# A change to a kernel

A Trainium2 kernel in raw Bass. Each change is traced through the code before it is run; then its result is given, and at the end why.

## The inputs

From the reference program:

~~~python
D_MODEL = 1024
BATCH = 1
SEQ = 256
DEPTH = 2
GRID_W = 64
NA_HEADS = 8
NA_HEAD_DIM = 64
NA_WIDTH = NA_HEADS * NA_HEAD_DIM
NA_ROWS = 8
NA_COLS = 16
Q_BLOCK_COLS = 16
KEY_BAND_COLS = Q_BLOCK_COLS + NA_COLS
N_COL_BLOCKS = GRID_W // Q_BLOCK_COLS
F_GROUPS = 4
F_GROUP_DIM = 128
F_WIDTH = F_GROUPS * F_GROUP_DIM
IN_COLS = 3 * NA_WIDTH + F_WIDTH + 2 * D_MODEL
D_FF = 2816
RMS_EPS = 1e-6
HEAD_DIM = 64
ROT_DIM = HEAD_DIM // 4
ROPE_THETA = 500000.0
NORM_EPS = 1e-6
Q_BLOCK = 128
SB_HEADS = 4
NSA_HEADS = 8
NSA_GROUPS = 2
NSA_HPG = NSA_HEADS // NSA_GROUPS
NSA_CMP_LEN = 32
NSA_CMP_STRIDE = 16
NSA_CMP_HIDDEN = 2 * HEAD_DIM
NSA_SEL_LEN = 64
NSA_SEL_N = 16
NSA_WINDOW = 512
NSA_FORCED_SCORE = 1.0e4
DSA_HEADS = 4
DSA_IDX_HEADS = 8
DSA_IDX_DIM = 32
DSA_IDX_ROT = DSA_IDX_DIM // 4
DSA_TOPK = 256
SB_W = SB_HEADS * HEAD_DIM
NSA_QW = NSA_HEADS * HEAD_DIM
NSA_KVW = NSA_GROUPS * HEAD_DIM
DSA_QW = DSA_HEADS * HEAD_DIM
D_IN = sum(IN_WIDTHS)
def setup_inputs(seed=0):
    out = dict(first_inputs(seed))
    for name, value in second_inputs(seed + 1).items():
        if name != "x":
            out[name + "_2"] = value
    return out
def setup_inputs(seed=0):
    import zlib
    import numpy as np
    out = dict(_drawn_inputs(seed))
    spreads = {}
    factors = {'ffn1_norm_2': 3.031,
     'nsa_q_norm_2': 8.0,
     'nsa_k_norm_2': 8.0,
     'dsa_q_norm_2': 8.0,
     'dsa_k_norm_2': 8.0,
     'ffn2_norm_2': 4.496}
    for name, (base, spread) in spreads.items():
        noise = np.random.default_rng([zlib.crc32(name.encode()), seed]).standard_normal(out[name].shape)
        drawn = base * np.exp(spread * noise) if base else spread * noise
        out[name] = jnp.asarray(drawn.astype(out[name].dtype))
    for name, factor in factors.items():
        out[name] = (out[name] * factor).astype(out[name].dtype)
    return out
~~~

## The kernel

This version passes the check below. Parts that the changes do not touch are left out, as marked.

~~~python
from contextlib import ExitStack
import numpy as np
from concourse import mybir
F32 = mybir.dt.float32
F32R = mybir.dt.float32r
ACT = mybir.ActivationFunctionType
ALU = mybir.AluOpType
AX = mybir.AxisListType
P = 128
D = 1024
KD = D // P
T = 256
# ... lines 13 to 17 left out
CH = 1024
SLOT = 3 * CH
# ... lines 20 to 25 left out
GRID_W, NA_ROWS, NA_COLS = 64, 8, 16
SCALE = DH ** -0.5
PAIRS = NA_HEADS // 2
MIX1_SLOTS = 16
SB_HEADS, NSA_HEADS, NSA_GROUPS, DSA_HEADS = 4, 8, 2, 4
IDX_HEADS, IDX_DIM, TOPK = 8, 32, 64
CMP_LEN, CMP_STRIDE = 32, 16
NCMP = T // CMP_STRIDE - CMP_LEN // CMP_STRIDE + 1
CB = 16
MIX2_SLOTS = 22
LOOP_SLOT = 12
class Stream:
    def __init__(self, nc, sb, sem, dram):
        self.nc, self.dram = nc, dram
        self.raw = [sb("w_raw_front", [P, 2, 2 * CH], F32), sb("w_raw_back", [P, 2, CH], F32)]
        self.hi = [sb("w_hi_front", [P, 2, 2 * CH], F32R), sb("w_hi_back", [P, 2, CH], F32R)]
        self.lo = [sb("w_lo_front", [P, 2, 2 * CH], F32R), sb("w_lo_back", [P, 2, CH], F32R)]
        self.loaded = [[sem(f"w_{part}_loaded{i}") for i in range(2)] for part in ("front", "back")]
        self.hi_done = [sem("w_front_hi"), sem("w_back_hi")]
        self.split = [sem("w_front_split"), sem("w_back_split")]
        self.used = [sem("w_front_used"), sem("w_back_used")]
    def load(self, sp, part, slot, parity):
        sp.wait_ge(self.split[part], slot + 1)
        at = slice(0, 2 * CH) if part == 0 else slice(2 * CH, SLOT)
        sp.dma_start(self.raw[part][:, parity], self.dram[slot][:, at]).then_inc(
            self.loaded[part][parity], 16)
    def load_slots(self, sp, first, count):
        with sp.Fori(0, count // 2) as i:
            for k in range(2):
                self.load(sp, 0, first + 2 * i + k + 1, 1 - k)
                self.load(sp, 1, first + 2 * i + k, k)
    def load_back_first(self, sp, first, count):
        with sp.Fori(0, count // 2) as i:
            for k in range(2):
                self.load(sp, 1, first + 2 * i + k, k)
                self.load(sp, 0, first + 2 * i + k + 1, 1 - k)
# ... lines 62 to 73 stand in the diff
            act.wait_ge(came, 16)
        else:
            act.wait_ge(self.loaded[0][parity], 8 * (base + slot - parity) + 16)
        act.wait_ge(self.used[0], (base + slot) * 2 + 2)
        at = slice(c * CH, (c + 1) * CH)
        self.nc.scalar.copy(self.hi[0][:, parity, at], self.raw[0][:, parity, at]).then_inc(done, 1)
    def feed(self, act, base, slot):
        self.round_hi(act, 0, base, slot + 1)
        self.round_hi(act, 1, base, slot)
    def rest(self, eng, part, slot, parity):
        eng.wait_ge(self.hi_done[part], slot + 1)
        eng.wait_ge(self.split[part], slot + 2)
        eng.tensor_tensor(
            self.lo[part][:, parity], self.raw[part][:, parity],
            self.hi[part][:, parity].bitcast(F32), ALU.subtract).then_inc(self.split[part], 1)
    def rest_half(self, eng, slot, parity, c, came, count, done):
        eng.wait_ge(came, count)
        eng.wait_ge(self.split[0], slot + 2)
        at = slice(c * CH, (c + 1) * CH)
        eng.tensor_tensor(
            self.lo[0][:, parity, at], self.raw[0][:, parity, at],
            self.hi[0][:, parity, at].bitcast(F32), ALU.subtract).then_inc(done, 1)
    def first_load(self, sp, piece, came):
        at = slice(piece * HALF, (piece + 1) * HALF)
        sp.dma_start(self.raw[0][:, 0, at], self.dram[0][:, at]).then_inc(came, 16)
    def second_load(self, sp, c, came):
        at = slice(c * CH, (c + 1) * CH)
        sp.dma_start(self.raw[0][:, 1, at], self.dram[1][:, at]).then_inc(came, 16)
    def first_hi(self, act, piece, came, done):
        act.wait_ge(came, 16)
        at = slice(piece * HALF, (piece + 1) * HALF)
        self.nc.scalar.copy(self.hi[0][:, 0, at], self.raw[0][:, 0, at]).then_inc(done, 1)
    def first_lo(self, dve, piece, came, count, done):
        dve.wait_ge(came, count)
        at = slice(piece * HALF, (piece + 1) * HALF)
        dve.tensor_tensor(
            self.lo[0][:, 0, at], self.raw[0][:, 0, at],
            self.hi[0][:, 0, at].bitcast(F32), ALU.subtract).then_inc(done, 1)
    def split_pair(self, dve, base, slot):
        self.rest(dve, 0, base + slot + 1, (slot + 1) % 2)
        self.rest(dve, 1, base + slot, slot % 2)
    def chunk(self, pe, base, slot, c):
        part = c // 2
        if c != 1:
            pe.wait_ge(self.split[part], base + slot + 3)
        return self.parts(slot, c)
    def parts(self, slot, c):
# ... lines 121 to 126 stand in the diff
        if c == 2:
            eng.wait_ge(self.used[1], base + slot + 3)
        else:
            eng.wait_ge(self.used[0], (base + slot) * 2 + 4 + c + 1)
class State:
    pass
def masked_scores(nc, out, neg_max, scores, bias, scale):
    return nc.vector.tensor_tensor_reduce(out, scores, bias, scale, 3.0e38, ALU.add, ALU.min,
                                          neg_max)
class Marks:
    def __init__(self, sem, prefix, totals):
        self.sem = {name: sem(prefix + name) for name in totals}
        self.totals = totals
        self.made = {name: 0 for name in totals}
    def inc(self, instruction, name):
        self.made[name] += 1
        instruction.then_inc(self.sem[name], 1)
    def need(self, eng, layer, name, k):
        eng.wait_ge(self.sem[name], layer * self.totals[name] + k)
    def after(self, eng, name):
        eng.wait_ge(self.sem[name], self.made[name])
    def check(self):
        assert all(self.made[n] == LAYERS * self.totals[n] for n in self.totals), {
            n: (self.made[n], self.totals[n]) for n in self.totals
            if self.made[n] != LAYERS * self.totals[n]}
def product(nc, out, a, b, start, stop):
    (ah, al), (bh, bl) = a, b
    nc.tensor.matmul(out, ah, bl, start=start, stop=False)
    nc.tensor.matmul(out, al, bh, start=False, stop=False)
    return nc.tensor.matmul(out, ah, bh, start=False, stop=stop)
def shared_state(nc, sb, ps, sem):
    s = State()
    s.nc = nc
    s.x = sb("x", [P, KD, T], F32)
    s.squares = sb("squares", [P, KD // 2, 2 * T], F32)
    s.eps = sb("eps", [P, 1], F32)
# ... lines 163 to 182 left out
    s.py = [ps(f"ps_y{i}", [P, HALF], F32) for i in range(4)]
    s.pa = [ps(f"ps_aux{i}", [P, HALF], F32) for i in range(2)]
# ... lines 185 to 214 left out
    at = (c0 % 2) * T
# ... lines 216 to 258 left out
def lead_scalar(s, w, base, slot0, n):
# ... lines 260 to 262 left out
    if n in HALF_AT:
        w.round_half(act, base, slot0 + 1, 0, s.half_hi)
        w.round_half(act, base, slot0 + 1, 1, w.hi_done[0])
        w.round_hi(act, 1, base, slot0)
# ... lines 267 to 276 left out
def first_scalar(s, w):
# ... lines 278 to 293 left out
    w.first_hi(act, 3, w.loaded[0][0], w.hi_done[0])
# ... lines 295 to 299 left out
    w.round_half(act, 0, 1, 1, w.hi_done[0])
    root(s, 0)
def residual(s, w, n, j, came):
    base, slot, c, factor = came
# ... lines 304 to 318 left out
    def low(k):
        dve.wait_ge(s.xh_ready, KD * n + k + 1)
        nc.vector.scalar_tensor_tensor(s.xl[:, k], s.x[:, k], g[:, k:k + 1],
                                       s.xh[:, k].bitcast(F32), ALU.mult, ALU.subtract).then_inc(
            s.xl_ready, 1)
# ... lines 324 to 334 left out
def first_enter(s, w):
    nc, dve = s.nc, s.nc.vector
    g = s.gains[0]
    def low(k):
        dve.wait_ge(s.xh_ready, k + 1)
        nc.vector.scalar_tensor_tensor(s.xl[:, k], s.x[:, k], g[:, k:k + 1],
                                       s.xh[:, k].bitcast(F32), ALU.mult, ALU.subtract).then_inc(
            s.xl_ready, 1)
# ... lines 343 to 357 left out
    w.first_lo(nc.vector, 3, w.hi_done[0], 1, w.split[0])
# ... lines 359 to 406 left out
        last = s.nc.tensor.matmul(
            bank[:, i * P:(i + 1) * P],
            s.rcol[:, first + i:first + i + 1].to_broadcast([P, P]), s.ident[:])
# ... lines 410 to 418 left out
def by_both(s, bank, part, k):
    nc = s.nc
    hi, lo = part
    cols = slice(k * P, (k + 1) * P)
# ... lines 423 to 427 left out
    last = nc.tensor.matmul(bank[:, 0:T], lo[:, cols], s.xh[:, k], start=False, stop=False)
    if k > 0:
        last = by_hi()
    return last
def by_high(s, bank, part, k):
    nc = s.nc
    hi, lo = part
    cols = slice(k * P, (k + 1) * P)
# ... lines 436 to 440 left out
def ffn_up(s, w, base, slot):
    pe = s.nc.tensor
    gate, bank = w.parts(slot, 0), s.pj[slot % 2]
    pe.wait_ge(w.hi_done[0], base + slot + 1)
# ... lines 445 to 447 left out
    pe.wait_ge(w.split[0], base + slot + 3)
    for k in range(KD):
        last = s.nc.tensor.matmul(bank[:, 0:T], gate[1][:, k * P:(k + 1) * P], s.xh[:, k],
                                  start=False, stop=k == KD - 1)
    w.taken(last, 0)
    part, bank = w.parts(slot, 1), s.pa[slot % 2]
    for k in range(KD):
        last = by_both(s, bank, part, k)
    w.taken(last, 1)
def ffn_first(s, w, base, slot0, n):
    pe = s.nc.tensor
    gate0, up0 = w.chunk(pe, base, slot0, 0), w.chunk(pe, base, slot0, 1)
    gate1, up1 = w.parts(slot0 + 1, 0), w.parts(slot0 + 1, 1)
# ... lines 461 to 463 left out
        for bank, part in three:
# ... lines 465 to 469 left out
        for bank, part in three:
# ... lines 471 to 473 left out
    for k in range(2, KD):
# ... lines 475 to 477 left out
        last = by_both(s, s.pj[1], gate1, k)
        if k == KD - 1:
            w.taken(last_gate, 0)
            w.taken(last_up, 1)
            w.taken(last, 0)
# ... lines 483 to 486 left out
        elif k == KD - 2:
            mean_squares(s, n)
    pe.wait_ge(w.split[0], base + slot0 + 4)
    for k in range(KD):
        last = by_both(s, s.pa[1], up1, k)
# ... lines 492 to 495 left out
    w.taken(last, 1)
WARM = 14
def ffn_start(s, w):
    pe = s.nc.tensor
    gate0, up0 = w.parts(0, 0), w.parts(0, 1)
    gate1, up1 = w.parts(1, 0), w.parts(1, 1)
# ... lines 502 to 504 left out
    def low(bank, part, k):
        return s.nc.tensor.matmul(bank[:, 0:T], part[1][:, k * P:(k + 1) * P], s.xh[:, k],
                                  start=False, stop=k == KD - 1)
# ... lines 508 to 523 left out
    for pair in (4, 6):
# ... lines 525 to 527 left out
        pe.wait_ge(w.split[0], 3)
        for k in (pair, pair + 1):
            last_up = by_both(s, s.pa[0], up0, k)
    w.taken(last_gate, 0)
    w.taken(last_up, 1)
# ... lines 533 to 537 left out
        last = low(s.pj[1], gate1, k)
    w.taken(last, 0)
    mean_squares(s, 0)
    pe.wait_ge(w.hi_done[0], 2)
# ... lines 542 to 545 left out
    pe.wait_ge(w.split[0], 4)
    for k in range(KD):
        last = low(s.pa[1], up1, k)
    w.taken(last, 1)
def ffn_down(s, w, base, slot, h_count, stop=False):
    nc, pe = s.nc, s.nc.tensor
    hi, lo = w.chunk(pe, base, slot, 2)
    pe.wait_ge(s.h_ready, h_count)
    par = slot % 2
    for c in range(KD):
        cols = slice(c * P, (c + 1) * P)
        last = product(nc, y_region(s, c, c + 1), (hi[:, cols], lo[:, cols]),
                       (s.hh[:, par], s.hl[:, par]), False, stop and c % 2 == 1)
        if stop and c % 2 == 1 and c < KD - 1:
            last.then_inc(s.y_bank, 1)
    w.taken(last, 2)
FIRST_DOWN = (0, 1, 4, 5, 6, 7, 2, 3)
def ffn_first_down(s, w, base, slot, h_count, n):
    nc, pe = s.nc, s.nc.tensor
    hi, lo = w.parts(slot, 2)
    par, rows = slot % 2, spread_count(n)
    pe.wait_ge(w.hi_done[1], base + slot + 1)
# ... lines 568 to 579 left out
    pe.wait_ge(w.split[1], base + slot + 3)
    for c in FIRST_DOWN:
        last = nc.tensor.matmul(y_region(s, c, c + 1), lo[:, c * P:(c + 1) * P], s.hh[:, par],
                                start=False, stop=False)
    w.taken(last, 2)
# ... lines 585 to 596 left out
def ffn_scalar(s, w, base, slot0, n, f):
# ... lines 598 to 601 left out
        at = s.act[:, slot % 2]
# ... lines 603 to 609 left out
    if n == 0:
        w.round_hi(act, 1, base, slot0)
    silu(0, slot0)
    w.round_hi(act, 0, base, slot0 + 2)
    if n == X2:
        first_norm_rows(s, n)
    w.round_hi(act, 1, base, slot0 + 1)
# ... lines 617 to 621 left out
def ffn_vector(s, w, base, slot0, n, f, came):
# ... lines 623 to 665 left out
    if n == 0:
# ... lines 667 to 669 left out
        w.rest_half(nc.vector, 1, 1, 1, w.hi_done[0], 2, w.split[0])
        inverse(s, n)
    else:
        slot1 = base + slot0 + 1
        w.rest_half(nc.vector, slot1, 1, 0, s.half_hi, HALF_AT[n] + 1, s.half_split)
        def second_half():
            w.rest_half(nc.vector, slot1, 1, 1, w.hi_done[0], slot1 + 1, w.split[0])
# ... lines 677 to 714 left out
def normed_vector(s, mark, g, n, between=None):
    nc, dve = s.nc, s.nc.vector
    dve.wait_ge(s.rbc_ready, spread_count(n))
    def scale(p):
        if p >= 2:
            mark.after(dve, "xn_ready")
# ... lines 721 to 725 left out
    def low(p):
        dve.wait_ge(mark.sem["xn_hi"], mark.made["xn_ready"] + 1)
        mark.inc(nc.vector.tensor_tensor(s.nl[:, 2 * p:2 * p + 2], s.scaled[p % 2][:],
                                         s.nh[:, 2 * p:2 * p + 2].bitcast(F32), ALU.subtract),
                 "xn_ready")
# ... lines 731 to 753 left out
def mix1_state(sb, s):
# ... lines 755 to 773 left out
    m.sum = sb("m1_exp_sum", [P, 2, 2], F32)
# ... lines 775 to 778 left out
def project(s, w, base, slot0, q, out, xn=None, between=None):
    nc, pe = s.nc, s.nc.tensor
    slot, c = slot0 + q // 3, q % 3
    hi, lo = w.parts(slot, c)
    if c != 1:
        pe.wait_ge(w.hi_done[c // 2], base + slot + 1)
# ... lines 785 to 788 left out
        part = hi[:, k * P:(k + 1) * P]
# ... lines 790 to 793 left out
    if c != 1:
        pe.wait_ge(w.split[c // 2], base + slot + 3)
    for k in range(KD):
        last = nc.tensor.matmul(out, lo[:, k * P:(k + 1) * P], s.nh[:, k], start=False,
                                stop=k == KD - 1)
    w.taken(last, c)
def wide_part(s, w, base, slot0, q0, j, banks, xh, xl, n=None):
    q = q0 + j
    hi, lo = w.chunk(s.nc.tensor, base, slot0 + q // 3, q % 3)
    for kk in range(2):
        k, cols = 2 * j + kk, slice(kk * HALF, (kk + 1) * HALF)
        if n is not None:
            wait_x(s, n, k)
        for i in range(TT):
            toks = slice(i * P, (i + 1) * P)
            last = product(s.nc, banks[i][:], (xh[:, k, toks], xl[:, k, toks]),
                           (hi[:, cols], lo[:, cols]), k == 0, k == KD - 1)
    w.taken(last, q % 3)
def project_wide(s, w, base, slot0, q0, banks, xn=None):
# ... lines 813 to 818 left out
def project_out(s, merged_hi, merged_lo, w, base, slot0, q0, mark, layer):
    pe = s.nc.tensor
    for k in O_ORDER:
        q = q0 + k
        hi, lo = w.chunk(pe, base, slot0 + q // 3, q % 3)
        mark.need(pe, layer, "m_ready", k + 1)
        for c in range(KD):
            cols = slice(c * P, (c + 1) * P)
# ... lines 827 to 831 left out
        w.taken(last, q % 3)
def mix1_tensor(s, m, mark, w, base, slot0, n, layer):
# ... lines 834 to 844 left out
    for j in range(8):
        if j >= 6:
            need("k_ready", j - 5)
        elif j >= 2:
# ... lines 849 to 870 left out
    def scores(job):
# ... lines 872 to 874 left out
        for e in range(2):
            rows = slice(e * DH, (e + 1) * DH)
# ... lines 877 to 893 left out
    def values(job):
# ... lines 895 to 898 left out
        elif job == 0:
# ... lines 900 to 907 left out
    def branch(c, j):
        q = Q_Y + c
        hi, lo = w.chunk(pe, base, slot0 + q // 3, q % 3)
        h_, l_ = ((m.oh, m.ol), (m.fh, m.fl))[j]
        for k in range(PAIRS):
            if c == 0 and j == 0:
                need("o_ready", TT * (k + 1))
            cols = slice((j * PAIRS + k) * P, (j * PAIRS + k + 1) * P)
            last = product(nc, s.pj[c % 2][:, j * T:(j + 1) * T], (hi[:, cols], lo[:, cols]),
                           (h_[:, k], l_[:, k]), k == 0, k == PAIRS - 1)
        if j == 0:
            w.taken(last, q % 3)
# ... lines 920 to 943 left out
def mix1_scalar(s, m, mark, w, base, slot0, n, layer):
# ... lines 945 to 958 left out
    w.round_hi(act, 1, base, slot0 + 2)
    normed_scalar(s, mark, layer, 0, 2)
    w.round_hi(act, 0, base, slot0 + 3)
# ... lines 962 to 989 left out
    for job in range(JOBS1 + 1):
# ... lines 991 to 997 left out
        if job == JOBS1 - 1:
            w.round_hi(act, 1, base, slot0 + 11)
        if job < JOBS1:
# ... lines 1001 to 1003 left out
            for e in range(2):
                mark.inc(nc.scalar.activation(m.sc[:, b, e], m.sc[:, b, e], ACT.Exp, scale=-1.0,
                                              bias=m.nmax[:, b, e:e + 1],
                                              accum_out=m.sum[:, b, e:e + 1]), "exp_ready")
        if job == JOBS1 - 1:
            sigmoid(0)
    w.round_hi(act, 0, base, slot0 + 12)
    sigmoid(1)
    for c in range(KD):
# ... lines 1013 to 1016 left out
        if c in MERGE1_CASTS:
            part, slot = MERGE1_CASTS[c]
            w.round_hi(act, part, base, slot0 + slot)
    w.round_hi(act, 1, base, slot0 + 15)
    w.round_hi(act, 0, base, slot0 + 16)
def mix1_vector(s, m, mark, w, base, slot0, n, layer):
# ... lines 1023 to 1025 left out
    def split(slot):
# ... lines 1027 to 1038 left out
    for j in range(PAIRS):
# ... lines 1040 to 1043 left out
        if j % 3 == 0:
            split(3 + j // 3)
    split(5)
# ... lines 1047 to 1053 left out
    for job in range(JOBS1 + 2):
        b = job % 2
        if job < JOBS1:
# ... lines 1057 to 1064 left out
            if job in SPLIT_JOBS1:
                split(6 + SPLIT_JOBS1.index(job))
        if job == JOBS1 + 1:
            w.rest(nc.vector, 1, base + slot0 + 11, 1)
        if job >= 2:
            done, i = job - 1, (job - 2) % TT
            need("pv_done", done)
            toks = slice(i * P, (i + 1) * P)
# ... lines 1073 to 1077 left out
        if job < JOBS1:
            need("exp_ready", 2 * job + 2)
            mark.inc(nc.vector.reciprocal(m.inv[:, b], m.sum[:, b]), "inv_sum")
            need("inv_sum", job + 1)
            for e in range(2):
                last = nc.vector.tensor_scalar(m.sc[:, b, e], m.sc[:, b, e], m.inv[:, b, e:e + 1],
                                               None, ALU.mult)
            mark.inc(last, "probs_ready")
    def low(part, slot):
        w.rest(nc.vector, part, base + slot0 + slot, slot % 2)
    def gated(c):
        q, b = Q_Y + c, c % 2
        need("sigmoid_ready", 2 * c + 2)
        w.wait_taken(dve, base, slot0 + q // 3, q % 3)
        mark.inc(nc.vector.tensor_tensor(m.gy[:, b].rearrange("p j t -> p (j t)"),
                                         m.gate[:, c].rearrange("p j t -> p (j t)"),
                                         s.pj[b][:], ALU.mult), "gated")
    def summed(c):
        need("gated", c + 1)
        mark.inc(nc.vector.tensor_tensor(m.m[:, c % 2], m.gy[:, c % 2, 0], m.gy[:, c % 2, 1],
                                         ALU.add), "summed")
    def merged_low(c):
        need("m_hi", c + 1)
        mark.inc(nc.vector.tensor_tensor(s.nl[:, c], m.m[:, c % 2], s.nh[:, c].bitcast(F32),
                                         ALU.subtract), "m_ready")
    for c in range(KD):
        gated(c)
        if c >= 1:
            merged_low(c - 1)
        summed(c)
        for part, slot in MERGE1_LOWS.get(c, ()):
            low(part, slot)
    low(0, 15)
    merged_low(KD - 1)
    low(1, 14)
    low(1, 15)
    low(0, 16)
def move_on(eng, sem, count, by):
    eng.wait_ge(sem, count)
    eng.sem_inc(sem, by)
GATES = 3 * KD
# ... lines 1119 to 1124 stand in the diff
ZN_W = ZN_NVW + NSA_GROUPS * DH
ZI_IK, ZI_IW, ZI_GATE, ZI_NVS, ZI_DK = 256, 288, 296, 320, 448
NQ_W, ROT = NSA_HEADS * DH, DH // 4
KD_AT = (NSA_HEADS + DSA_HEADS) * DH
NKV = 2 * NSA_GROUPS + 1
SBW = T + P
REPLACED = -3.0e38
NSA_JOBS = [(p, i, br) for p in range(NSA_HEADS // 2) for i in range(TT) for br in (1, 2)]
DSA_JOBS = [(p, i, 3) for p in range(DSA_HEADS // 2) for i in range(TT)]
JOBS = NSA_JOBS + DSA_JOBS
GROUPS = [(p, i) for p in range((NSA_HEADS + DSA_HEADS) // 2) for i in range(TT)]
def job_group(job):
    p, i, br = JOBS[job]
    return (p + (NSA_HEADS // 2 if br == 3 else 0)) * TT + i
VALUES_AT = {(job | 1) + 2 if job < len(JOBS) - 2 else len(JOBS): job for job in range(0, len(JOBS), 2)}
LAST_STEP = len(JOBS)
def score_bank(s, job, e):
    pair = ((s.py[0], s.py[1]), (s.py[3], s.pa[1]))[job % 2]
    return pair[0][:, e * P:(e + 1) * P] if JOBS[job][1] == 0 else pair[e][:, 0:T]
def out_bank(s, job):
    return s.pa[job // (len(JOBS) - 2)]
GATE_AT = dict(zip(list(range(18)) + [19, 20], range(4, GATES)))
TURN_LAG = 2
MERGE2_CASTS = {0: (1, 18), 1: (0, 19), 3: (1, 19), 4: (0, 20), 5: (1, 20), 6: (0, 21), 7: (1, 21)}
MERGE2_LOWS = {2: ((1, 18),), 3: ((0, 19),), 6: ((1, 19), (0, 20))}
MERGED_LOWS = {1: 0, 2: 1, 5: 2, 7: 3}
PCT_AT = 2
SORTED = 2
BACK_AT = {1: 10, **{step + 2: P2_GATE[g] // 3 + 1 for step, g in GATE_AT.items()
                     if P2_GATE[g] % 3 == 2}}
FRONT_AT = {step + 1: slot + 1 for step, slot in BACK_AT.items()}
MIX2_TOTALS = dict(
    sk_ready=2, wide_ready=10, z_done=4, zm_ready=4, abs_ready=4, e_ready=4,
    l_ready=4, sp_ready=4, d_done=4, dm_ready=4, w_ready=4, osb_done=2, osb_hi=2, osb_ready=2,
    xg_done=1, xb_ready=1, gate_ready=24, hid_ready=2,
    part_ready=1, sum_done=1, silu_exp=1, cmp2_done=1, kc_raw=1, square_ready=4, ms_ready=2, root_ready=2, vec_step=64,
# ... lines 1161 to 1168 left out
def mix2_state(sb, s):
# ... lines 1170 to 1190 left out
    m.xb = over[:, 9 * T:9 * T + CH].rearrange("p (a o g c) -> p a o g c", a=2, o=16, g=2)
# ... lines 1192 to 1202 left out
    m.kcbd = sb("m2_kc_block", [P, NSA_GROUPS, 2, CB], F32)
    m.gate = ([s.squares[:].rearrange("p i d -> p (i d)")[:, g * T:] for g in range(8)]
             + [s.over[:].rearrange("p k j t -> p (k j t)")[:, g * T:] for g in range(16)])
    m.part = s.act[:, 0]
    m.sig = s.act[:, 1, 0:2 * NSA_GROUPS * CB]
    m.fold = sb("m2_fold", [P, 2 * CB], F32)
    m.hidk = sb("m2_hidden_k", [P, NSA_GROUPS * CB], F32)
    m.hidv = sb("m2_hidden_v", [P, NSA_GROUPS, 4, CB], F32)
    m.kc = sb("m2_kc", [2 * CB, DH], F32)
    m.kcs = sb("m2_kc_square", [2 * CB, DH], F32)
    m.kc2 = sb("m2_kc_twice", [2 * CB, 2, DH], F32)
    m.stat = sb("m2_stats", [P, 4, TT * NG], F32)
    m.kstat = sb("m2_kc_stats", [2 * CB, 4], F32)
    m.turn = [m.qT[:, j] for j in range(4)]
    m.turn_kc = [s.act[0:2 * CB, 1, j * DH:(j + 1) * DH] for j in range(4)]
# ... lines 1218 to 1224 left out
    m.cs = sk[:, 1].rearrange("p (i h c) -> p i h c", i=TT, c=CB)
    m.cmx = sb("m2_cmp_max", [P, 2, TT * NSA_HEADS], F32)
    m.nmax = sb("m2_neg_max", [P, 2, 2], F32)
    m.sum = sb("m2_exp_sum", [P, 2, 2], F32)
# ... lines 1229 to 1235 left out
    m.cmask = sb("m2_cmp_mask", [P, TT, CB], F32)
# ... lines 1237 to 1239 left out
    m.ropec = sb("m2_rope_cmp", [2 * CB, 2, 8], F32)
    return m
def mix2_tensor(s, m, mark, w, base, slot0, n, layer):
# ... lines 1243 to 1253 left out
    def sb_scores(h0):
# ... lines 1255 to 1258 left out
        for h in (h0, h0 + 1):
            rows, bank = slice((h % 2) * DH, (h % 2 + 1) * DH), s.pj[h % 2]
            nc.tensor.matmul(bank[:, 0:T], m.sk[rows, h // 2, 0:P], m.sq[rows, h // 2], start=True,
                             stop=False)
        for h in (h0, h0 + 1):
            rows, bank = slice((h % 2) * DH, (h % 2 + 1) * DH), s.pj[h % 2]
# ... lines 1265 to 1273 left out
    def sb_out(pair):
        for h in (2 * pair, 2 * pair + 1):
            need("w_ready", h + 1)
            rows, cols = slice((h % 2) * DH, (h % 2 + 1) * DH), slice(h * DH, (h + 1) * DH)
# ... lines 1278 to 1282 left out
    def raw_part(part, k, out):
        hi, lo = part
        cols = slice(k * P, (k + 1) * P)
        return product(nc, out[:, 0:T], (hi[:, cols], lo[:, cols]), (s.xh[:, k], s.xl[:, k]),
                       k == 0, k == KD - 1)
    q0, q1 = w.chunk(pe, base, slot0, 0), w.chunk(pe, base, slot0, 1)
    k1 = w.parts(slot0 + 1, 0)
    for k in range(KD):
# ... lines 1291 to 1296 left out
        if k == KD - 1:
            w.taken(last_q0, 0)
            w.taken(last_q1, 1)
            w.taken(last_k1, 0)
        if k == KD - 2:
            mean_squares(s, n)
    k0 = w.chunk(pe, base, slot0, 2)
    for k in range(KD):
        last = raw_part(k0, k, s.pa[0])
        if k == 2:
            spread_rows(s, n)
    w.taken(last, 2)
    pe.wait_ge(s.zeroed, 1)
    pe.wait_ge(w.split[0], base + slot0 + 4)
    pe.wait_ge(s.rbc_ready, spread_count(n))
    for j in range(KD // 2):
        wide_part(s, w, base, slot0, P2_WIDE, j, s.py, s.xh, s.xl)
    sb_scores(0)
    project_wide(s, w, base, slot0, P2_WIDE + 4, s.py[2:4], (mark, layer))
    for h in (0, 1):
        sb_tails(h)
    need("wide_ready", 2)
    for a in range(2):
        for g in range(NSA_GROUPS):
            at = T + (a * NSA_GROUPS + g) * DH
            for i in range(TT):
                for e in range(2):
                    col = (a * NSA_GROUPS + g) * P + i * DH
                    last = nc.tensor.matmul(s.pa[1][e * DH:(e + 1) * DH, col:col + DH],
                                            m.zv[:, i, at:at + DH], s.ident[:, e::2])
    mark.inc(last, "xg_done")
    project_wide(s, w, base, slot0, P2_WIDE + 8, s.py[0:2])
    sb_out(0)
    sb_scores(2)
    need("wide_ready", 4)
    project_wide(s, w, base, slot0, P2_WIDE + 12, s.py[2:4])
    for h in (2, 3):
        sb_tails(h)
# ... lines 1335 to 1352 stand in the diff
        for i in range(TT):
            last = nc.tensor.transpose(s.pa[0][:, cq * T + i * P:cq * T + (i + 1) * P],
                                       m.zi[:, i, cq * P:(cq + 1) * P], s.ident[:])
    mark.inc(last, "iqT_done")
    need("iqd_ready", 1)
    need("dm_ready", 3)
    for i in range(TT):
        last = nc.tensor.transpose(s.pj[0][:, i * P:(i + 1) * P],
                                   m.ikdup[:, i].rearrange("p e d -> p (e d)"), s.ident[:])
    mark.inc(last, "ikT_done")
    def fold():
        need("part_ready", 1)
        pe.wait_ge(s.fold_made, 1)
        for a in range(2):
            last = nc.tensor.matmul(s.pa[1][:, a * 2 * CB:(a + 1) * 2 * CB], m.part[:, a * P:(a + 1) * P],
                                    m.fold[:])
        mark.inc(last, "sum_done")
    need("wide_ready", 6)
    width = ZN_W - NORM_W
    for j in range(2):
        q = P2_REST + j
        hi, lo = w.chunk(pe, base, slot0 + q // 3, q % 3)
        for kk in range(4):
            k, cols = 4 * j + kk, slice(kk * width, (kk + 1) * width)
            for i in range(TT):
                toks = slice(i * P, (i + 1) * P)
                last = product(nc, s.py[i][:, 0:width], (s.nh[:, k, toks], s.nl[:, k, toks]),
                               (hi[:, cols], lo[:, cols]), k == 0, k == KD - 1)
        w.taken(last, q % 3)
        if j == 0:
            fold()
    need("iqT_ready", 1)
    sb_out(1)
    need("hid_ready", 2)
    w2 = m.par[:, NORM_W + DH:NORM_W + 3 * DH]
    nc.tensor.matmul(s.pa[1][0:2 * CB, 0:DH], m.hidk[:], w2[:, 0:DH])
    mark.inc(nc.tensor.matmul(s.pa[1][:, DH:2 * DH], m.hidv[:].rearrange("p g r c -> p (g r c)"),
                              w2[:, DH:2 * DH]), "cmp2_done")
    def index(i):
        kw = (i + 1) * P
        for cq in range(2):
            for e in range(4):
                rows = slice(e * IDX_DIM, (e + 1) * IDX_DIM)
# ... lines 1396 to 1407 left out
    mark.inc(nc.tensor.transpose(s.pa[1][:, 0:2 * CB], m.kc2[:].rearrange("c e d -> c (e d)"),
                                 s.ident[0:2 * CB, 0:2 * CB]), "kcT_done")
# ... lines 1410 to 1438 left out
    for i in range(TT):
        for p in range(NSA_HEADS // 2):
            last = nc.tensor.matmul(s.pa[0][:, i * P + p * 2 * CB:i * P + (p + 1) * 2 * CB],
# ... lines 1442 to 1489 left out
    for step in range(LAST_STEP + 1):
        if step < len(JOBS):
# ... lines 1492 to 1496 left out
            if i == 0:
                last = nc.tensor.matmul(s.py[0 if step % 2 == 0 else 3][:, 0:2 * P],
                                        m.qT[:, qc, 0:P], m.kbd[:, kv, :, 0:P])
            else:
                for e in range(2):
                    rows = slice(e * DH, (e + 1) * DH)
                    last = nc.tensor.matmul(score_bank(s, step, e), m.qT[rows, qc, P:T],
                                            m.kbd[rows, kv, e])
            mark.inc(last, "scores_done")
        if step >= TURN_LAG:
            turn(step - TURN_LAG)
        if step in GATE_AT:
            gate(GATE_AT[step], {PCT_AT: turn_compressed, LAST_STEP: turn_last}.get(step))
        if step in VALUES_AT:
            values(VALUES_AT[step])
    for c in range(KD):
        q = P2_Y + c
        if c < 2:
            need("gate_ready", GATES - 1 + c)
        else:
            need("gated", 2 * (c - 1))
        hi, lo = w.chunk(pe, base, slot0 + q // 3, q % 3)
        for k in range(8):
            if c == 0 and k >= 2:
                need("o_ready", {6: 11, 7: 12}.get(k, 2 * (k - 1)))
            out = (s.pj[c % 2][:, 0:T] if k < 2 else s.pj[c % 2][:, T:2 * T] if k < 6
                   else s.pa[c % 2][:, 0:T])
            cols = slice(k * P, (k + 1) * P)
            last = product(nc, out, (hi[:, cols], lo[:, cols]), (m.oh[:, k], m.ol[:, k]),
                           k in (0, 2, 6), k in (1, 5, 7))
        w.taken(last, q % 3)
    project_out(s, s.nh, s.nl, w, base, slot0, P2_O, mark, layer)
def mix2_scalar(s, m, mark, w, base, slot0, n, layer):
    nc, act = s.nc, s.nc.scalar
    fed = [6]
    def need(name, k):
# ... lines 1533 to 1542 stand in the diff
    def gate(g):
        chunk(P2_GATE[g])
        mark.inc(nc.scalar.copy(m.gate[g][:, 0:T], s.pj[g % 2][:, 0:T]), "gate_ready")
    def wide(b, dests):
        chunk(P2_WIDE + 4 * b + 3 if b < 4 else P2_REST + 1)
        for i in range(TT):
            bank = s.py[2 * (b % 2) + i]
            if b == 0:
                mark.inc(nc.scalar.activation(dests[i], bank[:], ACT.Copy,
                                              scale=s.rcol[:, i:i + 1]), "wide_ready")
            else:
                if b == 1:
                    nc.scalar.copy(m.zn[:, i, NORM_W - DH:NORM_W], bank[:, ZI_DK:ZI_DK + DH])
                mark.inc(nc.scalar.copy(dests[i], bank[:, 0:dests[i].shape[-1]]), "wide_ready")
    def squares_of(h0, h1):
        for i in range(TT):
            mark.inc(nc.scalar.activation(m.squares[:, i, h0 * DH:h1 * DH],
                                          m.zn[:, i, h0 * DH:h1 * DH], ACT.Square), "square_ready")
    def sb_softplus(h):
        for k in (h, h + 1):
            need("abs_ready", k + 1)
            a = m.sw[:, k % 2, 0:SBW]
            mark.inc(nc.scalar.activation(a, a, ACT.Exp, scale=-1.0), "e_ready")
        for k in (h, h + 1):
            need("e_ready", k + 1)
            a = m.sw[:, k % 2, 0:SBW]
            mark.inc(nc.scalar.activation(a, a, ACT.Ln, bias=1.0), "l_ready")
    def sb_weights(h):
        for k in (h, h + 1):
            need("dm_ready", k + 1)
            a = m.sc[:, k % 2, 0:SBW]
            mark.inc(nc.scalar.activation(a, a, ACT.Exp), "w_ready")
    lead_scalar(s, w, base, slot0, n)
    root(s, n)
    w.feed(act, base, slot0 + 1)
    w.round_hi(act, 1, base, slot0 + 2)
    normed_scalar(s, mark, layer)
    w.round_hi(act, 0, base, slot0 + 3)
    fetch_table(s, n, ACT.Exp, 2)
    act.wait_ge(s.rcol_ready, n + 1)
    wide(0, [m.zv[:, i] for i in range(TT)])
    chunk(P2_WIDE + 4, False)
    sb_softplus(0)
    wide(1, [m.zi[:, i] for i in range(TT)])
    chunk(P2_WIDE + 8, False)
    sb_weights(0)
    need("wide_ready", 4)
    mark.inc(nc.scalar.activation(m.gsig[:], m.zi[:, :, ZI_GATE:ZI_NVS], ACT.Exp, scale=-1.0),
             "gate_exp")
    wide(2, [m.zn[:, i, HALF:2 * HALF] for i in range(TT)])
    need("wide_ready", 6)
    squares_of(NSA_HEADS, NG)
    sb_softplus(2)
    chunk(P2_WIDE + 12, False)
    wide(3, [m.zn[:, i, 0:HALF] for i in range(TT)])
    need("wide_ready", 8)
# ... lines 1599 to 1605 stand in the diff
    need("ikT_done", 1)
    mark.inc(nc.scalar.copy(m.ikT, s.pj[0][:, 0:T]), "ikT_ready")
    chunk(P2_CMP + 1, False)
    need("sum_done", 1)
    mark.inc(nc.scalar.activation(m.sig, s.pa[1][:, 0:4 * CB], ACT.Exp, scale=-1.0), "silu_exp")
    wide(4, [m.zn[:, i, NORM_W:ZN_W] for i in range(TT)])
    need("ms_ready", 1)
    mark.inc(nc.scalar.activation(m.stat[:, 2], m.stat[:, 1], ACT.Sqrt), "root_ready")
    need("ms_ready", 2)
    mark.inc(nc.scalar.activation(m.kstat[:, 2:3], m.kstat[:, 1:2], ACT.Sqrt), "root_ready")
    gate(0)
    need("idx_done", 1)
    for e in range(4):
        mark.inc(nc.scalar.activation(m.relu[e // 2][:, e % 2 * T:(e % 2 + 1) * T],
                                      s.py[e][:, 0:T], ACT.Relu), "relu_ready")
    gate(1)
    need("idx_done", 2)
    for e in range(4):
        mark.inc(nc.scalar.activation(m.relu[2 + e], s.py[e][:], ACT.Relu), "relu_ready")
    for b in range(3):
        if b == 1:
            gate(2)
        need("kT_done", b + 1)
        for e in range(2):
            rows = slice(e * DH, (e + 1) * DH)
            j0, j1 = max(2 * b - 1 + e, 0), min(2 * b + 1 + e, NKV)
            at = (j0 + 1 - e - 2 * b) * T
            last = nc.scalar.copy(m.kbd[rows, j0:j1, e], s.py[b][rows, at:at + (j1 - j0) * T]
                                  .rearrange("p (a t) -> p a t", a=j1 - j0))
        mark.inc(last, "kT_ready")
    for c3, bank in enumerate((3, 0, 1)):
        if c3 == 2:
            w.wait_taken(act, base, slot0 + P2_GATE[3] // 3, P2_GATE[3] % 3)
            mark.inc(nc.scalar.copy(m.gate[3][:, 0:T], s.pj[1][:, 0:T]), "gate_ready")
        need("qT_done", c3 + 1)
        mark.inc(nc.scalar.copy(m.qT[:, 2 * c3:2 * c3 + 2].rearrange("p a t -> p (a t)"),
                                s.py[bank][:]), "qT_ready")
    chunk(P2_GATE[3], False)
# ... lines 1644 to 1657 left out
    for step in range(LAST_STEP + TURN_LAG):
# ... lines 1659 to 1665 left out
        if step < len(JOBS):
            b, kw = step % 2, (JOBS[step][1] + 1) * P
            need("biased", step + 1)
            for e in range(2):
                at = m.scs[step % 3][:, e * kw:(e + 1) * kw]
                mark.inc(nc.scalar.activation(at, at, ACT.Exp, scale=-1.0, bias=m.nmax[:, b, e:e + 1],
                                              accum_out=m.sum[:, b, e:e + 1]), "exp_ready")
# ... lines 1673 to 1678 left out
    w.round_hi(act, 0, base, slot0 + 18)
    for c in range(KD):
# ... lines 1681 to 1684 left out
        if c in MERGE2_CASTS:
            part, slot = MERGE2_CASTS[c]
            w.round_hi(act, part, base, slot0 + slot)
    w.round_hi(act, 0, base, slot0 + 22)
def mix2_vector(s, m, mark, w, base, slot0, n, layer):
# ... lines 1690 to 1692 left out
    def step(ins):
        mark.inc(ins, "vec_step")
        mark.after(dve, "vec_step")
    def after(name):
        mark.after(dve, name)
    def low(part, slot):
        w.rest(nc.vector, part, base + slot0 + slot, slot % 2)
# ... lines 1700 to 1705 left out
    w.rest_half(nc.vector, slot1, 1, 1, w.hi_done[0], slot1 + 1, w.split[0])
# ... lines 1707 to 1713 left out
    for j, slot, c in ((1, 1, 0), (0, 0, 2)):
# ... lines 1715 to 1722 left out
    if layer == 0:
        nc.vector.tensor_reduce(m.fold[:], s.ident[:].rearrange("p (r c) -> p c r", c=2 * CB), AX.X,
                                ALU.add).then_inc(s.fold_made, 1)
    def masked(h0):
        for h in (h0, h0 + 1):
# ... lines 1728 to 1734 left out
            after("zm_ready")
# ... lines 1736 to 1746 left out
    def sb_split(pair):
        need("osb_done", pair + 1)
        mark.inc(nc.vector.tensor_copy(m.oh[:, pair], s.pa[0][:, 0:T]), "osb_hi")
        after("osb_hi")
        mark.inc(nc.vector.tensor_tensor(m.ol[:, pair], s.pa[0][:, 0:T],
                                         m.oh[:, pair].bitcast(F32), ALU.subtract), "osb_ready")
    def turn(x, half, cos, sin, name, bufs):
        shape = list(x.shape[:-1]) + [half]
        x1, x2 = x[..., 0:half], x[..., half:2 * half]
# ... lines 1756 to 1759 left out
        for buf in bufs:
            flat = buf[:, 0:size]
            t.append(flat.rearrange("p (i g f) -> p i g f", i=shape[1], f=half) if len(shape) == 4
# ... lines 1763 to 1768 left out
    def table(r, k, half):
# ... lines 1770 to 1792 left out
    for at, g in ((KD_AT, gq), (keys, gdq), (last_key, gq)):
        n_heads = 4 if at == KD_AT else 1
        k = m.par[:, at:at + n_heads * DH].rearrange("p (g f) -> p g f", f=DH)[:, :, ROT:DH]
        last = nc.vector.tensor_tensor(
            k, k, g.rearrange("p (g f) -> p g f", g=1)[:, :, ROT:DH].to_broadcast(
                [P, n_heads, DH - ROT]), ALU.mult)
    step(last)
    need("xg_done", 1)
    nc.vector.memset(m.xb[:].rearrange("p a o g c -> p (a o g) c")[:, :, NCMP:CB], 0.0)
    xg = s.pa[1][:].rearrange("p (a g c o) -> p a g c o", a=2, g=NSA_GROUPS, c=CB)
    pe_col = NORM_W + 3 * DH
    for a in range(2):
        for half in range(2):
            pos = m.par[:, pe_col + a * 16 + half * 8:pe_col + a * 16 + half * 8 + 8]
            last = nc.vector.tensor_tensor(
                m.xb[:, a, half * 8:half * 8 + 8, :, 0:NCMP].rearrange("p o g c -> p g c o"),
                xg[:, a, :, half:half + NCMP, :],
                pos.rearrange("p (x y o) -> p x y o", x=1, y=1).to_broadcast([P, 2, NCMP, 8]),
                ALU.add)
    mark.inc(last, "xb_ready")
    need("wide_ready", 4)
    turn(m.zi[:, :, 0:ZI_IW].rearrange("p i (g f) -> p i g f", f=IDX_DIM), 4,
         table(m.ropei, 0, 4), table(m.ropei, 1, 4), "iq_turned", m.turn)
    ik = m.zi[:, :, ZI_IK:ZI_IW].rearrange("p i (e d) -> p i e d", e=1)
    after("iq_turned")
    mark.inc(nc.vector.tensor_copy(m.ikdup[:], ik.to_broadcast([P, TT, 4, IDX_DIM])), "iqd_ready")
    step(nc.vector.tensor_scalar(m.iws[:], m.zi[:, :, ZI_IW:ZI_GATE],
                                 (IDX_HEADS * IDX_DIM) ** -0.5, None, ALU.mult))
    need("gate_exp", 1)
    step(nc.vector.tensor_scalar(m.gsig[:], m.gsig[:], 1.0, None, ALU.add))
    mark.inc(nc.vector.reciprocal(m.gsig[:], m.gsig[:]), "gate_sig")
    low(1, 5)
    low(0, 6)
    sb_split(0)
    masked(2)
    need("square_ready", 2)
    gain(NSA_HEADS, KD_AT // DH, ROT)
# ... lines 1830 to 1838 stand in the diff
    need("square_ready", 4)
    after("k_turned")
    step(gain(0, NSA_HEADS, ROT))
    turn(heads_of(0, NSA_HEADS), 8, table(m.rope, 0, 8), table(m.rope, 1, 8), "q_turned", m.turn)
    step(head_sums(0, NSA_HEADS))
    mark.inc(nc.vector.tensor_scalar(m.stat[:, 1], m.stat[:, 0], 1.0 / DH, EPS, ALU.mult, ALU.add),
             "ms_ready")
    need("silu_exp", 1)
    step(nc.vector.tensor_scalar(m.sig, m.sig, 1.0, None, ALU.add))
    step(nc.vector.reciprocal(m.sig, m.sig))
    mark.inc(nc.vector.tensor_tensor(m.hidk[:], m.sig[:, 0:2 * CB], s.pa[1][:, 0:2 * CB], ALU.mult),
             "hid_ready")
    of_v = [x[:, 2 * CB:4 * CB].rearrange("p (g a c) -> p g a c", g=NSA_GROUPS, a=1).to_broadcast(
        [P, NSA_GROUPS, 4, CB]) for x in (m.sig, s.pa[1])]
    mark.inc(nc.vector.tensor_tensor(m.hidv[:], *of_v, ALU.mult), "hid_ready")
    low(1, 8)
    low(0, 9)
    sb_split(1)
    def accumulate(i, h):
        kw = (i + 1) * P
        acc, wh = m.acc[:, i, 0:kw], m.iws[:, i, h:h + 1]
        cq, e = divmod(h, 4)
        need("relu_ready", 4 * i + e + 1)
        at = cq * kw + (0 if i else e % 2 * T)
        relu = m.relu[2 + e if i else e // 2][:, at:at + kw]
        if h == 0:
            ins = nc.vector.tensor_scalar(acc, relu, wh, None, ALU.mult)
        else:
            after("acc_ready")
            ins = nc.vector.scalar_tensor_tensor(acc, relu, wh, acc, ALU.mult, ALU.add)
        mark.inc(ins, "acc_ready")
    need("cmp2_done", 1)
    step(nc.vector.tensor_copy(m.kc[:], s.pa[1][0:2 * CB, 0:DH]))
    step(nc.vector.tensor_tensor(m.kcs[:], m.kc[:], m.kc[:], ALU.mult))
    step(nc.vector.tensor_reduce(m.kstat[:, 0:1], m.kcs[:], AX.X, ALU.add))
    mark.inc(nc.vector.tensor_scalar(m.kstat[:, 1:2], m.kstat[:, 0:1], 1.0 / DH, EPS, ALU.mult,
# ... lines 1875 to 1892 left out
    step(nc.vector.scalar_tensor_tensor(m.kc[:], m.kc[:], m.kstat[:, 3:4],
                                        m.par[0:2 * CB, NORM_W:NORM_W + DH], ALU.mult, ALU.mult))
    turn(m.kc[:], 8, m.ropec[:, 0], m.ropec[:, 1], "kc_raw", m.turn_kc)
    after("kc_raw")
    mark.inc(nc.vector.tensor_copy(m.kc2[:], m.kc[:].rearrange("c (e d) -> c e d", e=1)
                                   .to_broadcast([2 * CB, 2, DH])), "kc_dup")
# ... lines 1899 to 1902 left out
    for e in range(2):
        rows = slice(e * DH, (e + 1) * DH)
        last = nc.vector.tensor_copy(m.kcbd[rows, :, e],
                                     s.pa[1][rows, 0:2 * CB].rearrange("p (g c) -> p g c", c=CB))
# ... lines 1907 to 1909 left out
    def sort_round(i, r):
        kw = (i + 1) * P
        acc, work, causal = m.acc[:, i, 0:kw], m.work[:, i, 0:kw], m.causal[:, i, 0:kw]
        if r == 0:
            after("acc_ready")
# ... lines 1915 to 1931 left out
    step(nc.vector.tensor_tensor(
        m.cs[:], s.pa[0][:, 0:T].rearrange("p (i h c) -> p i h c", i=TT, c=CB),
        q_of.to_broadcast([P, TT, NSA_HEADS, CB]), ALU.mult))
    step(nc.vector.tensor_tensor(
        m.cs[:], m.cmask[:].rearrange("p i (h c) -> p i h c", h=1).to_broadcast(
            [P, TT, NSA_HEADS, CB]), m.cs[:], ALU.subtract))
    def over_keys(x):
        return x.rearrange("p (n c) -> p n c", c=1).to_broadcast([P, TT * NSA_HEADS, CB])
# ... lines 1940 to 1942 left out
    def compressed():
# ... lines 1944 to 1947 left out
        after("gate_sig")
# ... lines 1949 to 1953 left out
    for step_at in range(LAST_STEP + 3):
        if step_at < len(JOBS):
# ... lines 1956 to 1958 left out
            if job == len(NSA_JOBS):
                after("dbias_ready")
# ... lines 1961 to 1965 left out
            if job == 0:
                after("acc_ready")
            for e in range(2):
                at = slice(e * kw, (e + 1) * kw)
# ... lines 1970 to 1972 left out
        if 1 <= step_at <= len(JOBS):
# ... lines 1974 to 1977 left out
            mark.inc(nc.vector.reciprocal(m.inv[:, b], m.sum[:, b]), "inv_sum")
            after("inv_sum")
# ... lines 1980 to 1988 left out
        if step_at - 1 in VALUES_AT:
# ... lines 1990 to 1992 left out
            for g in range(job_group(job0), job_group(job0 + 1) + 1):
                at = (slice(0, P), 2 + g // TT, slice((g % TT) * P, (g % TT + 1) * P))
                out = bank[:, (g - job_group(job0)) * P:][:, 0:P]
                mark.inc(nc.vector.tensor_copy(m.oh[at], out), "o_hi")
                after("o_hi")
# ... lines 1998 to 2007 left out
    def low(part, slot):
        w.rest(nc.vector, part, base + slot0 + slot, slot % 2)
# ... lines 2010 to 2014 left out
    for c in range(KD):
# ... lines 2016 to 2029 left out
        for part, slot in MERGE2_LOWS.get(c, ()):
# ... lines 2031 to 2048 left out
def build(nc, a):
    with ExitStack() as ctx:
# ... lines 2051 to 2093 left out
        def _(sp):
# ... lines 2095 to 2098 left out
            w.first_load(sp, 3, w.loaded[0][0])
            w.second_load(sp, 0, s.lead_came[3])
            w.second_load(sp, 1, w.loaded[0][1])
# ... lines 2102 to 2128 left out
        def _(pool):
            pool.sem_inc(w.split[0], 2)
            pool.sem_inc(w.split[1], 2)
# ... lines 2132 to 2198 left out
def wide(mat):
    return [mat[2 * j * P:(2 * j + 2) * P].reshape(2, P, HALF).transpose(1, 0, 2).reshape(P, CH)
# ... lines 2201 to 2208 left out
def mix1_chunks(w_in, na_out, f_out, w_o):
    q, k, v, u, ga, gf = np.split(w_in, [512, 1024, 1536, 2048, 3072], axis=1)
# ... lines 2211 to 2233 left out
def mix2_chunks(w_in, w_gate, w1, br_a, br_b, br_c, w_out):
    widths = (256, 256, 256, 512, 128, 128, 128, 128, 128, 128, 24, 256, 64, 64, 256, 32, 8)
    (sb_q, sb_k, sb_v, nq, nkc, nvc, nks, nvs, nkw, nvw, ngate, dq, dk, dv, iq, ik, iw) = np.split(
        w_in, np.cumsum(widths)[:-1], axis=1)
    def cat(*parts):
        return np.concatenate(parts, axis=1)
# ... lines 2240 to 2242 left out
    comp = w1.reshape(2, 2, 8, P, P).transpose(0, 1, 3, 2, 4).reshape(4, P, CH)
    gates = [columns(part) for part in np.split(w_gate, 3, axis=1)]
# ... lines 2245 to 2258 left out
def block2_constants():
# ... lines 2260 to 2265 left out
    ends = np.arange(CB) * CMP_STRIDE + CMP_LEN - 1
    sb = mask(t[:, None] < t[None, :])
    return dict(
# ... lines 2269 to 2271 left out
        cmask=tiles(mask((ends[None, :] <= t[:, None]) & (np.arange(CB) < NCMP)[None, :])),
        hmask=(p[:, None] // CB == np.arange(NSA_HEADS)[None, :]),
        rope=tiles(rope_table(t, DH // 4)), ropei=tiles(rope_table(t, IDX_DIM // 4)),
        ropec=np.tile(rope_table(ends, DH // 4), (NSA_GROUPS, 1, 1)))
def kernel(**inputs):
# ... lines 2277 to 2291 left out
    for n, chunk in enumerate(chunks):
        stream[n // 3, :, n % 3 * CH:n % 3 * CH + chunk.shape[1]] = chunk
# ... lines 2294 to 2317 left out
~~~

## The check

Each version is built for the chip and then run in the instruction-level simulator with its race detector on. The run must end, and the outputs must be finite and agree with the reference within bounds. A version can fail by a data race, a semaphore race, a deadlock, NaN or inf, wrong values, a read of memory that it has not written, or a refusal by the build. The simulator fills memory that was never written with NaN and refuses most reads of bytes that still belong to an earlier tile.

## Change 1, to the kernel above

~~~diff
--- before.py
+++ after.py
@@ -62,12 +62,12 @@
     def load_mix2(self, sp, first):
         self.load_slots(sp, first, LOOP_SLOT)
         self.load_back_first(sp, first + LOOP_SLOT, MIX2_SLOTS - LOOP_SLOT)
-    def round_hi(self, act, part, base, slot):
+    def round_hi(self, act, part, base, slot, by=1):
         parity = slot % 2
         act.wait_ge(self.loaded[part][parity], 8 * (base + slot - parity) + 16)
         act.wait_ge(self.used[part], (base + slot) * (2 - part) + 2 - part)
         self.nc.scalar.copy(self.hi[part][:, parity], self.raw[part][:, parity]).then_inc(
-            self.hi_done[part], 1)
+            self.hi_done[part], by)
     def round_half(self, act, base, slot, c, done, came=None):
         parity = slot % 2
         if came is not None:
@@ -121,6 +121,12 @@
         part = c // 2
         at = slice((c % 2) * CH, (c % 2) * CH + CH)
         return self.hi[part][:, slot % 2, at], self.lo[part][:, slot % 2, at]
+    def unsplit(self, pe, base, slot, c):
+        part, parity = c // 2, slot % 2
+        if c != 1:
+            pe.wait_ge(self.loaded[part][parity], 8 * (base + slot - parity) + 16)
+        at = slice((c % 2) * CH, (c % 2) * CH + CH)
+        return self.raw[part][:, parity, at]
     def taken(self, last, c):
         last.then_inc(self.used[c // 2], 1)
     def wait_taken(self, eng, base, slot, c):
@@ -1119,6 +1125,7 @@
 P2_SBQ, P2_WIDE, P2_CMP, P2_REST, P2_G0, P2_Y = 0, 4, 20, 24, 26, 50
 P2_GATE = list(range(P2_G0, P2_Y))
 P2_O = P2_Y + KD
+UNSPLIT = ((1, 6), (0, 7), (1, 7))
 NG = NSA_HEADS + DSA_HEADS + 2 * NSA_GROUPS + 1
 NORM_W = NG * DH
 ZN_DV, ZN_NVW = NORM_W, NORM_W + DH
@@ -1335,18 +1342,18 @@
     need("xb_ready", 1)
     for j in range(4):
         q, a = P2_CMP + j, j // 2
-        parts = w.chunk(pe, base, slot0 + q // 3, q % 3)
-        for half in range(2):
-            for part in (1, 0):
-                for r in range(4):
-                    k = 4 * half + r
-                    o = (j % 2) * 8 + k
-                    last = nc.tensor.matmul(
-                        s.pa[1][r * 2 * CB:(r + 1) * 2 * CB, a * P:(a + 1) * P],
-                        m.xb[:, a, o].rearrange("p g c -> p (g c)"),
-                        parts[part][:, k * P:(k + 1) * P].bitcast(F32),
-                        start=o < 4 and part == 1, stop=o >= 12 and part == 0)
-        w.taken(last, q % 3)
+        slot, c = slot0 + q // 3, q % 3
+        raw = w.unsplit(pe, base, slot, c)
+        for k in range(KD):
+            o, r = (j % 2) * 8 + k, k % 4
+            last = nc.tensor.matmul(
+                s.pa[1][r * 2 * CB:(r + 1) * 2 * CB, a * P:(a + 1) * P],
+                m.xb[:, a, o].rearrange("p g c -> p (g c)"), raw[:, k * P:(k + 1) * P],
+                start=o < 4, stop=o >= 12)
+            if k == KD - 2:
+                w.taken(last, c)
+        if c > 0:
+            last.then_inc(w.split[c // 2], 1)
     need("iq_turned", 1)
     need("osb_ready", 1)
     for cq in range(2):
@@ -1533,10 +1540,10 @@
         mark.need(act, layer, name, k)
     def chunk(q, wait=True):
         while fed[0] <= q:
-            if fed[0] % 3 == 0:
-                w.round_hi(act, 1, base, slot0 + fed[0] // 3 + 1)
-            elif fed[0] % 3 == 2:
-                w.round_hi(act, 0, base, slot0 + fed[0] // 3 + 2)
+            part, slot = (1, fed[0] // 3 + 1) if fed[0] % 3 == 0 else (0, fed[0] // 3 + 2)
+            if fed[0] % 3 != 1 and (part, slot) not in UNSPLIT:
+                after = sum((part, slot + k) in UNSPLIT for k in (1, 2))
+                w.round_hi(act, part, base, slot0 + slot, 1 + after)
             fed[0] += 1
         if wait:
             w.wait_taken(act, base, slot0 + q // 3, q % 3)
@@ -1599,7 +1606,7 @@
     chunk(P2_CMP, False)
     squares_of(0, NSA_HEADS)
     sb_weights(2)
-    w.wait_taken(act, base, slot0 + (P2_CMP + 3) // 3, (P2_CMP + 3) % 3)
+    act.wait_ge(w.split[1], base + slot0 + (P2_CMP + 3) // 3 + 3)
     mark.inc(nc.scalar.copy(m.part, s.pa[1][:, 0:T]), "part_ready")
     need("iqT_done", 1)
     mark.inc(nc.scalar.copy(m.iqT[:].rearrange("p a t -> p (a t)"), s.pa[0][:]), "iqT_ready")
@@ -1830,9 +1837,6 @@
     step(gain(KD_AT // DH, NG, DH))
     turn(heads_of(NSA_HEADS, NG), 8, table(m.rope, 0, 8), table(m.rope, 1, 8), "k_turned", m.turn)
     softplus(2)
-    low(1, 6)
-    low(0, 7)
-    low(1, 7)
     step(head_sums(NSA_HEADS, NG))
     tails(2)
     low(0, 8)
~~~

### Trace

1. The hunks in order.
 - `round_hi` gets `by`, the amount added to `hi_done[part]`.
 - New `unsplit` waits on `loaded` and returns a slice of `raw`.
 - `UNSPLIT = ((1, 6), (0, 7), (1, 7))` names part and local slot.
 - The compression loop in `mix2_tensor` multiplies `raw` once into `s.pa[1]`, puts `used` on k = 6, and puts `split` on k = 7 where c > 0.
 - `chunk` in `mix2_scalar` skips the three roundings and passes `1 + after`.
 - The wait before `m.part` moves from `used[1]` to `split[1]`.
 - `mix2_vector` loses `low(1, 6)`, `low(0, 7)` and `low(1, 7)`.

2. Slots of the new reads. P2_CMP = 20, so q = 20..23 are (slot 6, c 2), (7, 0), (7, 1), (7, 2). These are back 6, front 7 and back 7, exactly the UNSPLIT entries. Closed.

3. Does `unsplit` see loaded data? Each parity of a part receives 16 per load, one load every two slots. For back 6, parity 0, the wait is 8*(base+slot0+6)+16, the form `round_hi` uses. c = 1 skips the wait because c = 0 of the same slot and part waited just before on PE. The next load into that parity needs `split` past the slot, which now comes from PE after the last read. Closed.

4. Operands and PSUM. The old code bitcast both weight pieces to F32 beside `m.xb`, which is F32; the raw tile is F32 in SBUF and the output remains `s.pa[1]`. Outputs start at partitions 0, 32, 64 and 96 for r = 0..3, with o = (j % 2)*8 + k. Start falls on o = 0..3, once per quadrant and per `a`; stop on o = 12..15. The start for a = 1 clears the bits of a = 0 columns, but those sums are complete and are not accumulated again. The Trainium skill's PSUM page says `first_mm` clears bits and not data. Closed.

5. Can PE's `split` increments come before DVE's for earlier slots? Take slot0 + base = 0 for the arithmetic. `split` starts at 2, so after slot n it is n + 3. Before q = 20, PE runs `project_wide(s, w, base, slot0, P2_WIDE + 12, ...)`, q = 16..19. q = 17 is slot 5, c = 2, and `w.chunk` waits `split[1]` >= 8, so back 5 is split. q = 18 is slot 6, c = 0, and waits `split[0]` >= 9, so front 6 is split. PE then makes `split[1]` 9 after q = 20, `split[0]` 10 after q = 22 and `split[1]` 11... the last needs recounting.

6. Correction of the last number in step 5: back 5 leaves 8, q = 20 gives 9, q = 23 gives 10. DVE's `low(1, 8)` waits 8 + 2 = 10, and `low(0, 8)` waits `split[0]` >= 10. Both are met exactly. The order of increments on each semaphore holds.

7. `used` moved to k = 6. The skipped slots have no `hi` or `lo` contents, so releasing those one matmul early frees nothing still read. `raw` is freed by `split` on k = 7. `m.part` needs the final bank contents: `split[1]` >= base+slot0+10 is the increment on k = 7 of q = 23. The TensorE page states that matmuls complete in program order, so this covers the earlier ones. Closed.

8. The count of `hi_done`. Its rule is slot + 1: `rest` waits `eng.wait_ge(self.hi_done[part], slot + 1)`. `fed` starts at 6, and the roundings made by `chunk` are:
 - fed 6: back 3. 8: front 4. 9: back 4. 11: front 5. 12: back 5. 14: front 6. 15: back 6 (skip). 17: front 7 (skip). 18: back 7 (skip). 20: front 8. 21: back 8.
 `after = sum((part, slot + k) in UNSPLIT for k in (1, 2))` gives:
 - back 3: slots 4, 5, so 0.
 - back 4: slots 5, 6; 6 is in the tuple, so 1, `by` = 2.
 - back 5: slots 6, 7, so 2, `by` = 3.
 - front 4: slots 5, 6, so 0.
 - front 5: slots 6, 7; 7 is in the tuple, so 1, `by` = 2.
 - front 6: slots 7, 8, so 1, `by` = 2.
 Back gets 3 extra for 2 skipped slots, front 2 extra for 1. The k = 2 term counts a skipped slot even where the slot between is still rounded.

9. Who can pass early? After front 5, `hi_done[0]` is 7 instead of 6. DVE's `low(0, 6)` waits for 7. After back 4, `hi_done[1]` is 6, and `low(1, 5)` waits for 6. Is each still held by another wait?

10. `low(1, 5)`: DVE has passed `need("gate_exp", 1)`. On ACT, `chunk(P2_WIDE + 8, False)` reaches fed = 12 and issues back 5 before the Exp that makes `gate_exp`. The skill gives ScalarE a strict FIFO queue, so back 5's copy is ahead of that increment. This one has cover.

11. `low(0, 6)`: it stands right after `low(1, 5)`. Front 6 is issued at fed = 14, first reached in `wide(2, ...)`, whose chunk argument is 4 + 8 + 3 = 15. That call follows the `gate_exp` activation on ACT, so `gate_exp` gives no order. The other wait, `split[0]` >= 8, only shows front 5 split. The ALU instructions between are DVE's own. After `gate_exp`, therefore, ACT may be writing `hi[0][:, 0]` (2048 columns) while DVE reads the same bytes in `raw - hi`. DVE also no longer inherits ACT's waits on `loaded[0][0]` and on `used[0]` >= 14, so its write of `lo[0][:, 0]` is not ordered after PE's slot 4 reads either.

12. The timing does not separate them. ACT goes from the gate Exp to front 6 once `used[0]` allows; DVE goes through one add, one reciprocal and a 1024-column subtract. Whichever comes first, no semaphore joins the read to the write. The surplus also persists: after front 8, `hi_done[0]` is 10 where 9 is due, so later front subtracts and PE waits on `hi_done` run a slot ahead.

13. Does the surplus block anyone or mix incrementers? All waits are `wait_ge`, so a high count cannot hang. `hi_done` is raised only by ACT in order in the printed lines. An increment above 1 on a compute instruction: the skill's overview says compute semaphores step by 1, without saying that a larger one is refused, so a build refusal is possible but not shown.

14. Weighing. The slots, PSUM use and `split` handover hold. The `after` sum is wrong at front 5 and back 4, and front 6 has no other order between ACT's rounding and DVE's subtract. The conflict lies on the same SBUF bytes and exists on every schedule. Wrong values could follow but the race is met first. The forecast is a data race on `hi[0][:, 0]`, the slot 6 front buffer, with `raw` and `lo` of that parity also exposed.

Verdict before the run: it fails with a data race (chance of passing: 4 in 100).

### Result

The version failed with a data race.

~~~text
RaceCondition: Single-core race (core 0)
READ(w_hi_front) without proper synchronization with prior op WRITE(w_hi_front) which is Activation instruction #723, but this READ is only synchronized with Activation instructions through #722.
Prior Instruction I-1752 : ACT TensorCopy out=[dt.float32r@w_hi_front_set:[[4096, 128], [1, 2048]]] in=[dt.float32@w_raw_front_set:[[4096, 128], [1, 2048]]]  update:S[w_front_hi]+=2
Current Instruction I-4744 : DVE TensorTensor wait:S[w_front_split]>=150 out=[dt.float32r@w_lo_front_set:[[4096, 128], [1, 2048]]] in=[dt.float32@w_raw_front_set:[[4096, 128], [1, 2048]], dt.float32@w_hi_front_set:[[4096, 128], [1, 2048]]] op=AluOpType.subtract  update:S[w_front_split]++1
~~~

## Trying a fix

Steps 8 and 11 found this: front 5 adds 2, letting `low(0, 6)` through. The ACT copy's `+=2` on an even slot can only be front 6; DVE's `w_front_split>=150` is slot + 2, absolute slot 148. Each rounding must credit only skipped slots directly following it.

~~~diff
--- before.py
+++ after.py
@@ -1543,5 +1543,7 @@
             part, slot = (1, fed[0] // 3 + 1) if fed[0] % 3 == 0 else (0, fed[0] // 3 + 2)
             if fed[0] % 3 != 1 and (part, slot) not in UNSPLIT:
-                after = sum((part, slot + k) in UNSPLIT for k in (1, 2))
+                after = 0
+                while (part, slot + after + 1) in UNSPLIT:
+                    after += 1
                 w.round_hi(act, part, base, slot0 + slot, 1 + after)
             fed[0] += 1
~~~

Front 5 and back 4 now add 1, front 6 adds 2 and back 5 adds 3. Front then reads 6, 8, 9 after slots 5, 6, 8, and back reads 5, 8, 9 after 4, 5, 8, each at least slot + 1 and never early. No surplus reaches later slots. The remaining risk is a second fault that the race hid, in the PE increments of `split` or in the raw products' values; the recounted handovers make that unlikely. Chance of passing: 89 in 100.

The patched version passed the check.

The run confirms that the recounted increments and the `split` handover pass the check in build and simulator; the patched version was not run on a chip. The `while` loop cures the count and keeps all three skipped splits and the single `raw` products. It removes the back 4 surplus through the same line. It adds no wait and gives up no part of the change.

## Why change 1 failed

A wait for `hi_done[part]` >= slot + 1 shows by itself that a rounded slot is rounded only if the count cannot reach slot + 1 before that slot's rounding is done. The credit for a skipped slot may therefore come with the last rounding before it, as in the patch, or later, as long as the count is made up in time for the next slot that is waited for. The rule comes from the waits in `rest` and `project`. Before the change, each rounding made its own increment of 1.

A chip has the same missing order: DVE may subtract an old `hi` (not run).

The trace in hindsight. Step 8 decided it, with step 11: front 5 gets `by` = 2, and nothing else orders front 6's rounding before `low(0, 6)`. Step 5's "`split[1]` 11" is false; the value after q = 23 is 10, as step 6 itself corrected. Step 8's totals hold: back 3 extra for 2 skipped slots, front 2 for 1. Step 13's doubt about a larger increment is settled for build and simulator: the failing version ran with `+=2`, and the patched version still uses 2 and 3. For back 4, step 10 found `low(1, 5)` covered by `gate_exp`. The slot-ahead surplus of step 12 is gone as well.

To carry over. When skipped producer steps are made up by larger increments of a counting semaphore, recount its value after each remaining step and check that no increment covers a slot that is still to be produced.
